# A change to a kernel

A Trainium2 kernel in raw Bass. Each change is traced through the code before it is run; then its result is given, and at the end why.

## The inputs

From the reference program:

~~~python
D_MODEL = 2048
BATCH = 1
SEQ = 256
DEPTH = 1
ATTN_WIDTH = D_MODEL // 2
CONV_WIDTH = D_MODEL - ATTN_WIDTH
D_MIX = ATTN_WIDTH + CONV_WIDTH
DIFF_HEAD_DIM = 64
N_DIFF_HEADS = ATTN_WIDTH // (2 * DIFF_HEAD_DIM)
CONV_KERNEL = 31
Q_BLOCK = 128
PEER_HEADS = 8
PEER_KEYS = 128
N_EXPERTS = PEER_KEYS * PEER_KEYS
PEER_TOPK = 16
PEER_KEY_DIM = 256
PEER_TOK_BLOCK = 64
EPS = 1e-6
IN_COLS = 3 * ATTN_WIDTH + 2 * CONV_WIDTH
kernel_name = "hybrid_diffattn_conformer_peer_block"
_drawn_inputs = setup_inputs
def setup_inputs(seed: int = 0) -> dict:
    key = jax.random.key(seed)
    ks = jax.random.split(key, 24)
    D = D_MODEL
    f32 = jnp.float32
    nrm = lambda k, shape, s: jax.random.normal(k, shape, f32) * s
    gain = lambda k, shape: 1.0 + nrm(k, shape, 0.05)
    return {
        "x": nrm(ks[0], (BATCH, SEQ, D), 1.0),
        "c": nrm(ks[1], (BATCH, D), 1.0),
        "w_ada": nrm(ks[2], (DEPTH, D, 6 * D), 0.2 * D ** -0.5),
        "b_ada": nrm(ks[3], (DEPTH, 6 * D), 0.01),
        "g_pre_mix": gain(ks[4], (DEPTH, D)),
        "g_post_mix": gain(ks[5], (DEPTH, D)),
        "g_pre_ffn": gain(ks[6], (DEPTH, D)),
        "g_post_ffn": gain(ks[7], (DEPTH, D)),
        "w_in": nrm(ks[8], (DEPTH, D, IN_COLS), D ** -0.5),
        "lambda_q1": nrm(ks[9], (DEPTH, DIFF_HEAD_DIM), 0.1),
        "lambda_k1": nrm(ks[10], (DEPTH, DIFF_HEAD_DIM), 0.1),
        "lambda_q2": nrm(ks[11], (DEPTH, DIFF_HEAD_DIM), 0.1),
        "lambda_k2": nrm(ks[12], (DEPTH, DIFF_HEAD_DIM), 0.1),
        "g_subln": gain(ks[13], (DEPTH, 2 * DIFF_HEAD_DIM)),
        "conv_w": nrm(ks[14], (DEPTH, CONV_KERNEL, CONV_WIDTH), CONV_KERNEL ** -0.5),
        "conv_b": nrm(ks[15], (DEPTH, CONV_WIDTH), 0.01),
        "conv_ln_g": gain(ks[16], (DEPTH, CONV_WIDTH)),
        "conv_ln_b": nrm(ks[17], (DEPTH, CONV_WIDTH), 0.01),
        "w_out": nrm(ks[18], (DEPTH, D_MIX, D), D_MIX ** -0.5),
        "peer_wq": nrm(ks[19], (DEPTH, D, PEER_HEADS * PEER_KEY_DIM), D ** -0.5),
        "peer_k1": nrm(ks[20], (DEPTH, PEER_KEYS, PEER_KEY_DIM // 2), (PEER_KEY_DIM // 2) ** -0.5),
        "peer_k2": nrm(ks[21], (DEPTH, PEER_KEYS, PEER_KEY_DIM // 2), (PEER_KEY_DIM // 2) ** -0.5),
        "peer_u": nrm(ks[22], (DEPTH, N_EXPERTS, D), D ** -0.5),
        "peer_v": nrm(ks[23], (DEPTH, N_EXPERTS, D), (PEER_HEADS * PEER_TOPK) ** -0.5),
    }
def setup_inputs(seed=0):
    import zlib
    import numpy as np
    out = dict(_drawn_inputs(seed))
    spreads = {}
    factors = {'g_pre_mix': 3.672,
     'g_post_mix': 4.355,
     'g_post_ffn': 8.0,
     'lambda_q1': 8.0,
     'lambda_k1': 8.0,
     'lambda_k2': 31.777,
     'g_subln': 5.113,
     'conv_b': 8.0,
     'conv_ln_g': 5.733,
     'conv_ln_b': 8.0,
     'lambda_q2': 2.778}
    for name, (base, spread) in spreads.items():
        noise = np.random.default_rng([zlib.crc32(name.encode()), seed]).standard_normal(out[name].shape)
        drawn = base * np.exp(spread * noise) if base else spread * noise
        out[name] = __import__('jax').numpy.asarray(drawn.astype(out[name].dtype))
    for name, factor in factors.items():
        out[name] = (out[name] * factor).astype(out[name].dtype)
    return out
~~~

## The kernel

This version passes the check below. Parts that the changes do not touch are left out, as marked.

~~~python
from contextlib import ExitStack
import math
import concourse.bass as bass
from concourse import mybir
P = 128
D = 2048
T = 256
TD = 192
TS = T - TD
SLICES = P // TS
KC = D // P
HEADS = 8
# ... lines 13 to 16 left out
PEER_HEADS = 8
KEYS = 128
TOPK = 16
EPS = 1e-6
LAMBDA_INIT = 0.8 - 0.6 * math.exp(-0.3 * 0)
SCALE = 1.0 / math.sqrt(HEAD_DIM)
SLOPES = [2.0 ** (-8.0 * (h + 1.0) / HEADS) for h in range(HEADS)]
FAR = 1e30
LOWEST = -3e38
# ... lines 26 to 32 left out
EXPERT_BLOCKS = KEYS
def at(i, step, first):
    return first if i is None else i * step + first
class Phase:
    def __init__(self, before, n, per, plain=(), groups=()):
        self.n, self.per, self.plain, self.before, self.groups = n, per, plain, before, groups
# ... lines 39 to 47 left out
    def count(self, j, i, back=0):
# ... lines 49 to 51 left out
PH_WQ = Phase(PH_Q0, BLOCKS // 4 - 1, 8)
PH_UP = Phase(PH_WQ, EXPERT_BLOCKS // 32, 16, groups=tuple(range(22, 30)))
PH_MID = Phase(PH_UP, EXPERT_BLOCKS // 32, 16, groups=(30, 31, 4, 11, 12, 13, 14, 15))
PH_THIRD = Phase(PH_MID, EXPERT_BLOCKS // 32, 16, groups=(5, 6, 7, 8, 9, 10, 16, 17))
PH_LAST = Phase(PH_THIRD, EXPERT_BLOCKS // 32, 16, groups=(0, 1, 2, 3, 18, 19, 20, 21))
PH_DOWN = Phase(PH_LAST, EXPERT_BLOCKS // 8, 16)
U_ORDER = [4 * g + i for ph in (PH_UP, PH_MID, PH_THIRD, PH_LAST) for i in range(4) for g in ph.groups]
# ... lines 59 to 71 left out
B_UP = PH_UP.block
B_END = B_UP + EXPERT_BLOCKS
GROUPS = EXPERT_BLOCKS // 4
ROWS = PEER_HEADS * TOPK // SLICES
TWO_ROWS, SIX_ROWS = (9, 11, 13, 15), (0, 1, 3, 4, 5, 6, 8, 9, 11, 12, 13, 14)
DOTS = {PH_MID: (TWO_ROWS, ()), PH_THIRD: (SIX_ROWS, SIX_ROWS), PH_LAST: (SIX_ROWS, SIX_ROWS)}
LATE_STEPS, LATE_AT = PH_DOWN.n - 2, 9
DOT_ROWS, DOT_STEPS, first, steps = {}, {}, 0, 0
for ph, (peeled, looped) in DOTS.items():
# ... lines 81 to 83 left out
N_DOT_STEPS, EARLY_ROWS = steps, first
assert EARLY_ROWS + LATE_STEPS == ROWS
ROW_BUF = [n % 3 for n in range(EARLY_ROWS)]
ROW_NTH = [ROW_BUF[:n + 1].count(ROW_BUF[n]) for n in range(EARLY_ROWS)]
PUTS_SECOND, PUTS_FIRST = PEER_HEADS * TOPK // 2, PEER_HEADS * TOPK
PUTS = PUTS_SECOND + PUTS_FIRST
HEAD_ROWS = ROWS // PEER_HEADS
PUT_ORDER = [(tt, h, k) for h in range(PEER_HEADS) for tt, picks in ((0, TOPK), (1, TOPK // 2)) for k in range(picks)]
# ... lines 92 to 98 left out
def v_place(step, m):
    return m if step >= FOUR_FROM else m % 2
# ... lines 101 to 107 left out
def build_block(nc, x, c, c_row, w_ada, w_gate_f, b_cols, g_cols, rows, w_front, lambdas, g_subln, conv_w,
                conv_vecs, peer_wq, peer_keys, peer_u, u_rows, peer_v, v_rows, out):
    with ExitStack() as ctx:
        def sb(name, shape, dt=F32):
            return ctx.enter_context(nc.sbuf_tensor(name, shape, dt))
        def sem(name):
            return ctx.enter_context(nc.semaphore(name))
        big = sb("big", [P, KEYS * TD + 3 * D])
# ... lines 116 to 118 left out
        def region(start, *shape):
            n = int(math.prod(shape))
            v = big[:, start:start + n]
            if len(shape) == 2:
                v = v.rearrange("p (a b) -> p a b", b=shape[1])
            if len(shape) == 3:
                v = v.rearrange("p (a b c) -> p a b c", b=shape[1], c=shape[2])
            return v
# ... lines 127 to 154 left out
        diag = region(30464, 2, P)
        ff_tok = region(18432, 2, D)
        squares = region(8192, 8, 512)
        s_all = region(12288, 16, 2 * KEYS)
        rt = 0
        h_twice = region(8192, KC, P)
        h_tok = region(28672, D)
        x_back = region(14336, 2, D)
        f_second = region(12288, D)
        gate_f = region(4096, D)
        st = region(rt, 2, KEYS)
        st2 = region(rt + 256, 2, KEYS)
        cand = region(rt + 512, TOPK, TOPK)
# ... lines 168 to 174 stand in the diff
        gate_sum = region(rt + 1920, 16)
        idx = region(rt + 2048, 2, 16, TOPK)
        idx1, idx2 = idx[:, 0], idx[:, 1]
        put_f = region(rt + 1936, 2, TOPK)
        picked = region(rt + 2560, 3 * SLICES, PEER_HEADS, TOPK // SLICES)
        ix16 = sb("ix16", [P, 2, TOPK], U32)
        pos16 = sb("pos16", [P, 3, TOPK], U32)
        with nc.sbuf_tensor("raw", [P, RING, UNIT], F32) as raw:
            pass
        w_low = sb("w_low", [P, RING, UNIT], F32R)
        with nc.sbuf_tensor("early", [P, 5 * D], F32) as early:
            pass
        a2 = sb("a2", [P, KC * 2 * T], F32R)
        w_hi = sb("w_hi", [P, 2, UNIT], F32R)
# ... lines 189 to 191 left out
        acc_gate = early[:, 4 * D:5 * D]
        pairs = [raw[:, 2 * n:2 * n + 2, :].rearrange("p a b -> p (a b)") for n in range(RING // 2)]
        mod_slots = pairs
        w_slots = [early[:, n * D:(n + 1) * D] for n in range(4)]
        got = [region(24576 + n * D, D) for n in range(2)]
        v_got = [got[0], early[:, 3072:3072 + D], region(0, D), region(D, D)]
        acc = early[:, 3072 + D:3072 + 2 * D]
        highs = [w_hi[:, 0, :], w_hi[:, 1, :], a2[:, 3072 + 2 * D:3072 + 2 * D + UNIT]]
        ones = sb("ones", [P, P])
        ident = sb("ident", [P, P])
        iota = sb("iota", [P, P])
        cT = sb("cT", [P, KC])
        b_col = sb("b_col", [P, 4, KC])
        g_col = sb("g_col", [P, 2, KC])
        macc = sb("macc", [P, 4, KC])
        modc = sb("modc", [P, 4, KC])
        gsub = sb("gsub", [P, 1])
        x_st = sb("x_st", [P, 2])
        o_st = sb("o_st", [P, 4])
        m_ss, m_st = sb("m_ss", [P, 2, 4]), sb("m_st", [P, 2])
        x2_ss, x2_st = sb("x2_ss", [P, 2, 2]), sb("x2_st", [P, 2])
        f_ss, f_st = sb("f_ss", [P, 2, 4]), sb("f_st", [P, 2])
        sel = sb("sel", [P, 2 * P + 2 * PUTS_SECOND + TD])
        put = sel[:, 0:2 * PUTS].rearrange("p (m n) -> p m n", m=2)
        put_at = sel[:, 0:PUTS].bitcast(U32)
        put_gate = sel[:, PUTS:2 * PUTS]
        third = sb("third", [P, D])
        weights_in = [third[:, n * 4 * TD:(n + 1) * 4 * TD].rearrange("p (a t) -> p a t", t=TD) for n in range(2)]
        token = sb("token", [P, 2])
        row_info = sb("row_info", [P, 2, ROWS])
        row_gate, row_ix = row_info[:, 0, :], row_info[:, 1, :].bitcast(U32)
        dots, row_act = sb("dots", [P, ROWS]), sb("row_act", [P, ROWS])
        dots_now = sb("dots_now", [P, len(SIX_ROWS) // 2, 2])
        pair = sel[:, 2 * PUTS:2 * PUTS + TD]
        low = sb("low", [P, TD], F32R)
# ... lines 227 to 232 stand in the diff
        rcp = [tiny[:, 24:28], tiny[:, 28:32]]
        ps = ctx.enter_context(nc.psum_tensor("ps", [P, 8, 512], F32))
        x_saved = nc.dram_tensor("x_saved", (P, 2 * D), F32, kind="Internal").ap()
        gate_saved = nc.dram_tensor("gate_saved", (1, D), F32, kind="Internal").ap()
        weights = nc.dram_tensor("weights", (P, KEYS * TD), F32, kind="Internal").ap()
        weight_elements = weights.rearrange("p (n o) -> (p n) o", o=1)
        landed = [sem(f"landed{j}") for j in range(RING // 2)]
        mod_first = [sem(f"mod_first{j}") for j in range(SLOTS)]
        mod_in = [sem(f"mod_in{j}") for j in range(SLOTS)]
        w_in = [sem(f"w_in{j}") for j in range(SLOTS)]
        mod_used, w_used = sem("mod_used"), sem("w_used")
        c_in, x_in, small_in, bias_in, last_bias_in = (sem("c_in"), sem("x_in"), sem("small_in"), sem("bias_in"),
# ... lines 245 to 250 left out
        vec, s_first = sem("vec"), sem("s_first")
# ... lines 252 to 264 left out
        ln_sum, ln_mean, ln_cent, ln_sq, ln_var, ln_root, ln_n, z_ready = (
            sem("ln_sum"), sem("ln_mean"), sem("ln_cent"), sem("ln_sq"), sem("ln_var"), sem("ln_root"),
            sem("ln_n"), sem("z_ready"))
        gate_sum_ready, gate_made = sem("gate_sum_ready"), sem("gate_made")
        mix_first = sem("mix_first")
        mix_sq, mix_gated, m_var, m_root = sem("mix_sq"), sem("mix_gated"), sem("m_var"), sem("m_root")
        x2_ready, x2_sq, x2_var, x2_root, x2_diag = (sem("x2_ready"), sem("x2_sq"), sem("x2_var"),
                                                     sem("x2_root"), sem("x2_diag"))
        turned_first, h_first = sem("turned_first"), sem("h_first")
        turned, mod_f, h_hi, h_ready = sem("turned"), sem("mod_f"), sem("h_hi"), sem("h_ready")
        h_put = sem("h_put")
        x2_saved, x2_back = sem("x2_saved"), sem("x2_back")
        gate_f_sum, gate_f_made, gate_f_saved, gate_f_back = (sem("gate_f_sum"), sem("gate_f_made"),
# ... lines 278 to 284 stand in the diff
        at_made = sem("at_made")
        twice_made, h_turned, h_tok_made = sem("twice_made"), sem("h_turned"), sem("h_tok_made")
        picked_ready, row_info_in = sem("picked_ready"), sem("row_info_in")
        row_in = [sem(f"row_in{n}") for n in range(3)]
        late_row_in, row_acted = sem("late_row_in"), sem("row_acted")
        v_row_in = [sem(f"v_row_in{n}") for n in range(4)]
        row_used, v_row_used, dots_put, row_gelu, row_act_made = (sem("row_used"), sem("v_row_used"), sem("dots_put"),
                                                                  sem("row_gelu"), sem("row_act_made"))
        pair_made, f_put_act, f_put_dve, f_paired = (sem("pair_made"), sem("f_put_act"), sem("f_put_dve"),
                                                     sem("f_paired"))
        hi_used, ident_put = sem("hi_used"), sem("ident_put")
        summed, low_put = sem("summed"), sem("low_put")
        at_hi, at_lo = sem("at_hi"), sem("at_lo")
# ... lines 298 to 301 left out
        def by_vector(ph, n, i):
            return ph in (PH_LAST, PH_DOWN) or ph is PH_THIRD and (n >= 0 or i is not None)
        def strip_of(ph, n, i):
            if n >= 0:
                return at(i, 1, 4 * ph.groups[n])
            if i is None:
# ... lines 308 to 315 left out
        def high_at(ph, j):
            return highs[HIGH_AT[j]] if ph is PH_DOWN else highs[ph.nth(j) % 2]
        def high_back(ph, j, i):
            return HIGH_BACK[j] if ph is PH_DOWN and (i is not None or j >= 2) else 2
        def late(i):
            return bass.ds(at(i, 1, EARLY_ROWS - 1), 1)
        @block.sync
        def _(sp):
            def bring(ph, i, w, block0=0, after=None):
                for n in range(ph.blocks):
                    block = ph.block + n
                    if block < RING // 2 and i is None:
# ... lines 328 to 330 left out
                    src = w[block0 + n] if i is None else \
                        w[bass.ds(i * ph.blocks + block0 + n, 1)].rearrange("o p n -> (o p) n")
# ... lines 333 to 359 left out
            def weights_group(g, i):
                src = weights[:, bass.ds(at(i, 8 * TD, 4 * TD * g), 4 * TD)]
# ... lines 362 to 402 left out
            for ph, w, block0 in ((PH_UP, peer_u, 0), (PH_MID, peer_u, EXPERT_BLOCKS // 4),
                                  (PH_THIRD, peer_u, EXPERT_BLOCKS // 2), (PH_LAST, peer_u, 3 * EXPERT_BLOCKS // 4)):
                bring(ph, None, w, block0, gate_last if ph is PH_UP else None)
# ... lines 406 to 417 left out
        def _(gp):
# ... lines 419 to 421 left out
            gp.affine_select(out=ident[:, :], in_=ident[:, :], compare_op=ALU.not_equal, fill=1.0, base=0,
                             pattern=[[-1, P]], channel_multiplier=1).then_inc(consts, 1)
            gp.iota(iota[:, :], pattern=[[1, P]], base=0, channel_multiplier=0,
                    allow_small_or_imprecise_dtypes=True).then_inc(consts, 1)
            gp.iota(distm[:, 0:128], pattern=[[-1, 128]], base=0, channel_multiplier=1,
                    allow_small_or_imprecise_dtypes=True).then_inc(pool, 1)
            gp.iota(distm[:, 128:384], pattern=[[-1, 256]], base=128, channel_multiplier=1,
                    allow_small_or_imprecise_dtypes=True).then_inc(pool, 1)
            gp.wait_ge(pool, 3)
            gp.affine_select(out=distm[:, 0:128], in_=distm[:, 0:128], compare_op=ALU.is_ge, fill=FAR, base=0,
                             pattern=[[-1, 128]], channel_multiplier=1).then_inc(consts, 1)
            gp.affine_select(out=distm[:, 128:384], in_=distm[:, 128:384], compare_op=ALU.is_ge, fill=FAR,
                             base=128, pattern=[[-1, 256]], channel_multiplier=1).then_inc(consts, 1)
            gp.memset(upad[:, :, 0:PAD], 0.0).then_inc(consts, 1)
            gp.memset(weights_in[0][:, :, :], 0.0).then_inc(zeros_made, 1)
            for tt in range(2):
                gp.iota(token[:, tt:tt + 1], pattern=[[0, 1]], base=tt * P, channel_multiplier=1,
# ... lines 439 to 449 left out
            def gather(n, table, where, done):
                gp.indirect_dma_start(where, None, table, bass.IndirectOffsetOnAxis(ap=row_ix[:, n:n + 1], axis=0))\
                    .then_inc(done, 16)
            def put_weights(n):
# ... lines 454 to 456 left out
                if k == 0 and tt == 0:
                    gp.wait_ge(sel_ready, 2 * (h + 1))
                elif k == 0:
                    gp.wait_ge(put_in, 16 * SLICES * (h + 1))
                if k == 0 and h:
                    gp.wait_ge(weights_put[tt], 16 * h * (TOPK // SLICES if tt else TOPK))
                c = h * (TOPK // SLICES) + k if tt else PUTS_SECOND + h * TOPK + k
                gp.indirect_dma_start(weight_elements, bass.IndirectOffsetOnAxis(ap=put_at[:, c:c + 1], axis=0),
# ... lines 465 to 479 left out
            def v_row(step, m):
                n, place = V_PER * step + m, v_place(step, m)
# ... lines 482 to 486 left out
                elif step == FOUR_FROM and place >= 2:
                    gp.wait_ge(at_lo, 3 * (place - 1))
                else:
                    gp.wait_ge(v_row_used, n - (3 if step > FOUR_FROM else 1))
                gather(n, v_rows, v_got[place], v_row_in[place])
            gp.wait_ge(row_info_in, 16 * SLICES * PEER_HEADS)
            for step in range(PH_DOWN.n):
                for m in range(V_PER):
                    if 1 <= step <= LATE_STEPS and m == (2 if step > FOUR_FROM else 0):
                        late_row(EARLY_ROWS + step - 1)
                    v_row(step, m)
        @block.scalar
        def _(act):
# ... lines 500 to 510 left out
            act.activation(tiny[:, 5:6], ones[:, 0:1], ACT.Sqrt).then_inc(x_root, 1)
# ... lines 512 to 521 left out
            for b in range(8):
                act.wait_ge(xn_ready, b + 1)
                act.activation(hT[:, 2 * b:2 * b + 2, :].rearrange("p a b -> p (a b)"), ps[:, b, :], ACT.Copy)\
                    .then_inc(xn_put, 1)
            for k in range(KC):
                act.wait_ge(xn_put, k // 2 + 1)
                act.wait_ge(mod_made, k + 1)
                act.activation(hT[:, k, :], hT[:, k, :], ACT.Identity, bias=modc[:, 0, k:k + 1],
                               scale=modc[:, 1, k:k + 1]).then_inc(h_made_first, 1)
# ... lines 531 to 537 left out
            def put_qk(p, j):
# ... lines 539 to 542 left out
                act.activation(qk[:, QK_BLOCKS * (p % 2) + j, :], ps[:, e % 2, 0:T], ACT.Copy).then_inc(qk_evac, 1)
            def put_v(p):
# ... lines 545 to 547 left out
                act.activation(v_tok[:, p % 2, :, :].rearrange("p a b -> p (a b)"), ps[:, 4, :], ACT.Copy)\
                    .then_inc(v_evac, 1)
            def exps(h):
                act.wait_ge(neg_max, h + 1)
                for m in range(2):
                    for qb, (a, b) in enumerate(((0, 128), (128, 384))):
                        done = act.activation(probs[:, h % 2, m, a:b], probs[:, h % 2, m, a:b], ACT.Exp,
                                              bias=mx[h % 2][:, 2 * m + qb:2 * m + qb + 1], scale=SCALE,
                                              accum_out=sums[h % 2][:, 2 * m + qb:2 * m + qb + 1])
                done.then_inc(exp_done, 1)
            def put_aT(h):
# ... lines 559 to 561 left out
                act.activation(aT[:, h % 2, :], ps[:, 6, 0:384], ACT.Copy).then_inc(aT_copied, 1)
# ... lines 563 to 571 left out
            def head_norm(p):
# ... lines 573 to 575 left out
                for col in range(4):
                    done = act.activation(o_n[:, col // 2, (col % 2) * P:(col % 2 + 1) * P],
                                          ps[:, 7, col * P:(col + 1) * P], ACT.Copy, scale=o_st[:, col:col + 1])
                done.then_inc(on_ready, 1)
            def put_y(p):
                act.wait_ge(oT_ready, p + 1)
                act.activation(yT[:, 2 * p:2 * p + 2, :].rearrange("p a b -> p (a b)"), ps[:, 6, :], ACT.Copy,
                               scale=gsub[:, 0:1]).then_inc(y_ready, 1)
            act.dma_start(g_row, rows[2, :].partition_broadcast(P)).then_inc(g_row_in, 16)
            for p in range(PAIRS):
# ... lines 586 to 600 left out
                else:
                    act.wait_ge(lam_dots, 2)
                    act.activation(lam_exp, lam_sum, ACT.Exp).then_inc(lam_e, 1)
# ... lines 604 to 613 left out
            for ch in range(CONV_CHUNKS):
                act.wait_ge(ln_n, 1 + ch // 4)
                act.activation(convT[:, ch, :], convT[:, ch, :], ACT.Silu, bias=conv_v[:, 2, ch:ch + 1],
                               scale=conv_v[:, 1, ch:ch + 1]).then_inc(z_ready, 1)
# ... lines 618 to 645 left out
            def hi(ph, j, i):
# ... lines 647 to 651 left out
                if h >= 2 or i is not None:
                    back = high_back(ph, j, i)
                    act.wait_ge(hi_used, ph.count(j, i, back))
                    act.wait_ge(lo_ready, ph.count(j, i, back))
                act.activation(high_at(ph, j), raw[:, s % RING, :], ACT.Copy).then_inc(hi_ready, 1)
# ... lines 657 to 663 left out
            def first_half(k):
                act.wait_ge(turned_first, k + 1)
                act.activation(h_full[:, k, 0:P], turned_chunk(k)[:, 0:P], ACT.Identity, bias=modc[:, 2, k:k + 1],
                               scale=modc[:, 3, k:k + 1]).then_inc(h_first, 1)
# ... lines 668 to 694 left out
            act.dma_start(x_saved, x_tok.rearrange("p a b -> p (a b)")).then_inc(x2_saved, 16)
            act.wait_ge(w_used, N_W)
            def high_chunk(k):
                act.wait_ge(turned, k + 1)
                cols = slice(P if k < FIRST_PLAIN else 0, T)
                act.activation(h_full[:, k, cols], turned_chunk(k)[:, cols], ACT.Identity, bias=modc[:, 2, k:k + 1],
                               scale=modc[:, 3, k:k + 1]).then_inc(h_put, 1)
                act.wait_ge(h_put, k + 1)
                act.activation(a_hi[:, k, :], h_full[:, k, :], ACT.Copy).then_inc(h_hi, 1)
# ... lines 704 to 710 left out
            def put_q(blk):
                bank = (MIX_SECOND + MIX_FIRST)[blk // 2]
                act.activation(qT[:, blk, :], ps[:, bank, (blk % 2) * T:(blk % 2 + 1) * T], ACT.Copy)\
                    .then_inc(gemm_evac, 1)
            def copy_scores(k):
                act.wait_ge(sc_ready, k + 1)
                act.activation(s_all[:, 2 * k:2 * k + 2, :],
                               ps[:, MIX_SECOND[k % 4], :].rearrange("p (a b) -> p a b", a=2), ACT.Copy)\
                    .then_inc(sc_copied, 1)
            act.activation(ident_r[:, :], ident[:, :], ACT.Copy).then_inc(ident_put, 1)
# ... lines 721 to 728 left out
            for j in range(2):
                hi(PH_UP, j, None)
            act.wait_ge(split_used, 2 * KC)
            for blk in range(8, BLOCKS):
                put_q(blk)
            def whole(b0, i, per):
                act.wait_ge(split_used, at(i, 2 * per, 2 * b0 + 2))
            def put_low(b0, i, per):
                act.wait_ge(split_used, at(i, 2 * per, 2 * b0 + 2))
                act.activation(low[:, :], ps[:, b0 % 2, TD:2 * TD], ACT.Copy).then_inc(low_put, 1)
            def gelu(ph, n, i):
                act.wait_ge(summed, at(i, ph.blocks, ph.block + n - B_UP + 1))
                place = strip_of(ph, n, i)
                strip = routed_v[:, bass.ds(place, 1), :].rearrange("p o t -> p (o t)")
# ... lines 743 to 751 stand in the diff
                k = TOPK // SLICES
                dst = put[n * TS:(n + 1) * TS, :, bass.ds(at(i, k, k * b), k)]
                src = picked[0:TS, 3 * n:3 * n + 2, bass.ds(at(i, 1, b), 1), :].rearrange("p m o k -> p m (o k)")
                act.dma_start(dst, src).then_inc(put_in, 16)
            def row_head(b, n, i):
                k = TOPK // SLICES
                dst = row_info[n * TS:(n + 1) * TS, :, bass.ds(at(i, k, k * b), k)]
                src = picked[TS:P, 3 * n + 1:3 * n + 3, bass.ds(at(i, 1, b), 1), :].rearrange("p m o k -> p m (o k)")
                act.dma_start(dst, src).then_inc(row_info_in, 16)
            def pair_steps(j, b, i):
                if j == 1:
                    pair_exp(b, i)
# ... lines 764 to 766 left out
                    row_head(b, j - 8, i)
                if j == 13:
                    act.wait_ge(put_in, at(i, 16 * SLICES, 16 * SLICES * (b + 1)))
                    act.wait_ge(row_info_in, at(i, 16 * SLICES, 16 * SLICES * (b + 1)))
            def up_unit(ph, j, i, first=False):
                hi(ph, j, i)
                m, per = j // 2, ph.blocks
                if j % 2 and not (first and m == 0):
                    put_low(ph.block + m - 1, i, per)
                if first and m < 2:
                    return
                if j % 2 == 0:
                    gelu(ph, m - 2, i)
# ... lines 780 to 787 stand in the diff
                if j == 6:
                    for n in range(2):
                        act.activation(h_twice[:, :, n * TS:(n + 1) * TS], h_full[:, :, TD:T], ACT.Copy)\
                            .then_inc(twice_made, 1)
                if j == 11:
                    act.wait_ge(gate_f_made, 4)
                    act.dma_start(gate_saved, gate_row[0:1, :]).then_inc(gate_f_saved, 16)
                if j == 14:
                    for g in range(4):
                        act.wait_ge(h_turned, g + 1)
                        act.activation(h_tok[:, g * 512:(g + 1) * 512], ps[:, 4 + g, :], ACT.Copy)\
# ... lines 799 to 815 stand in the diff
            with act.Fori(1, PH_THIRD.n) as i:
                for j in range(PH_THIRD.per):
                    up_unit(PH_THIRD, j, i)
            for j in range(PH_LAST.per):
                if j == 2:
                    act.wait_ge(sel_ready, 2 * PEER_HEADS)
                up_unit(PH_LAST, j, None)
            with act.Fori(1, PH_LAST.n) as i:
                for j in range(PH_LAST.per):
                    up_unit(PH_LAST, j, i)
            def high_group(g, i, made):
                act.wait_ge(at_made, made)
                b = 4 * (g % 2)
                act.activation(a_down[:, b:b + 4, P:P + TD], routed_v[:, bass.ds(at(i, 8, 4 * g), 4), :], ACT.Copy)\
                    .then_inc(at_hi, 1)
            def down(i, last=False):
                for j in range(PH_DOWN.per):
                    if i is not None or j >= 2:
# ... lines 834 to 837 left out
                    if j == 14 and i is not None and not last:
# ... lines 839 to 853 left out
            def put_pairs(b):
                act.wait_ge(split_used, PH_DOWN.s_end - 1 + b // 6)
                act.activation(f_second[:, (b - 4) * 512:(b - 3) * 512], ps[:, b, :], ACT.Copy).then_inc(f_put_act, 1)
# ... lines 857 to 866 left out
            act.activation(tiny[:, 5:6], ones[:, 0:1], ACT.Sqrt).then_inc(x_root, 1)
# ... lines 868 to 880 left out
        def _(pe):
# ... lines 882 to 885 left out
            def product(ph, n, i, ahead=None):
                b = ph.block + n
                if i is None and b < B_UP + 2:
# ... lines 889 to 891 left out
                for half in range(2):
                    if half and (b > B_UP or i is not None) and not by_vector(ph, n - 1, i):
# ... lines 894 to 904 left out
                    pe.wait_ge(hi_ready, ph.count(j, i))
# ... lines 906 to 911 left out
                    pe.wait_ge(lo_ready, ph.count(j, i))
# ... lines 913 to 1158 left out
            def ahead_up(u, i):
                if u == 6:
                    pe.wait_ge(sc_copied, 8)
# ... lines 1162 to 1174 left out
            for n in range(PH_UP.blocks):
                product(PH_UP, n, None, ahead=ahead_up)
                if n == 0:
                    pe.wait_ge(gemm_evac, BLOCKS)
                    pe.wait_ge(sc_copied, 4)
                    for k in range(4, 8):
                        expert_scores(k)
            with pe.Fori(1, PH_UP.n) as i:
                for n in range(PH_UP.blocks):
                    product(PH_UP, n, i)
            for n in range(PH_MID.blocks):
                product(PH_MID, n, None)
            with pe.Fori(1, PH_MID.n) as i:
                for n in range(PH_MID.blocks):
                    product(PH_MID, n, i)
# ... lines 1190 to 1195 left out
            def down(i):
                for j in range(PH_DOWN.per):
# ... lines 1198 to 1200 left out
                    pe.wait_ge(hi_ready, PH_DOWN.count(j, i))
                    first, low, second = (a_down[:, blk, P:2 * P], a_down[:, blk, 0:P], a_down[:, blk, 2 * P:3 * P])
                    high, lower = high_at(PH_DOWN, j), w_low[:, j % RING]
                    for m, (tt, a, w) in enumerate(((0, first, high), (0, low, high), (1, second, high),
                                                    (0, first, lower), (1, second, lower))):
                        if m == 3:
                            done.then_inc(hi_used, 1)
                            pe.wait_ge(lo_ready, PH_DOWN.count(j, i))
                        for n in range(2):
                            done = pe.matmul(ps[:, 4 * tt + 2 * (j % 2) + n, :], a, w[:, n * 512:(n + 1) * 512],
                                             start=i is None and blk == 0 and m in (0, 2), stop=False,
# ... lines 1212 to 1230 left out
        def _(dve):
            count = [0]
            def link(ins):
                count[0] += 1
                ins.then_inc(vec, 1)
                dve.wait_ge(vec, count[0])
            def bcast_t(v, n=KC):
                return v[:, None, :].to_broadcast([P, n, T])
            def lo(ph, j, i):
                s = ph.s + j
                if j not in ph.plain:
                    dve.wait_ge(hi_ready, ph.count(j, i))
                    dve.tensor_tensor(w_low[:, s % RING, :], raw[:, s % RING, :], high_at(ph, j).bitcast(F32),
                                      ALU.subtract).then_inc(lo_ready, 1)
                if j % 2 and by_vector(ph, j // 2 - 1, i) and ph is not PH_DOWN:
# ... lines 1246 to 1248 left out
            def sum_block(ph, n, i):
                dve.wait_ge(low_put, at(i, ph.blocks, ph.block + n - B_UP + 1))
                dve.tensor_tensor(routed_v[:, bass.ds(strip_of(ph, n, i), 1), :].rearrange("p o t -> p (o t)"),
                                  ps[:, (ph.block + n) % 2, 0:TD], low_read, ALU.add).then_inc(summed, 1)
            def dots_at(ph, j, i):
                halves = DOTS[ph][0 if i is None else 1]
# ... lines 1255 to 1257 left out
                row = DOT_ROWS[ph] + (len(DOTS[ph][0]) // 2 if i is not None else 0)
                first = row - (per if i is not None else 0)
                buf, cols, steps = ROW_BUF[row + n], slice(half * UNIT, (half + 1) * UNIT), DOT_STEPS[ph]
                in_loop = per // len(set(ROW_BUF[row:row + per]))
                if half == 0:
                    dve.wait_ge(row_in[buf], at(i, 16 * in_loop, 16 * (ROW_NTH[row + n] - (in_loop if i is not None else 0))))
                if n == 0 and half == 0:
                    if steps < 0 or steps == 0 and i is None:
# ... lines 1266 to 1273 left out
                if j == halves[-1]:
                    many = len(halves) // 2
                    dve.wait_ge(row_used, at(i, per, first + many))
                    dve.tensor_tensor(dots[:, bass.ds(at(i, per, first), many)], dots_now[:, 0:many, 0],
# ... lines 1278 to 1333 left out
            def conv_taps(a, b):
                for step in range(a, b):
                    ch, j = 2 * (step // (2 * TAPS)) + step % 2, step % (2 * TAPS) // 2
# ... lines 1337 to 1339 left out
                    else:
                        dve.wait_ge(tap, step - 1)
# ... lines 1342 to 1394 left out
            link(dve.tensor_tensor(neg_lam, lam_exp[:, 1:2], lam_exp[:, 0:1], ALU.subtract))
# ... lines 1396 to 1423 left out
            dve.tensor_tensor(convT, convT, bcast_t(stat[:, 0, :], 8), ALU.subtract).then_inc(ln_cent, 1)
# ... lines 1425 to 1478 left out
            def variance(st, done):
                dve.tensor_scalar(st, st, 1.0 / D, EPS, ALU.mult, ALU.add).then_inc(done, 1)
# ... lines 1481 to 1513 left out
            x2_diagonal(1)
            def low_chunk(k):
                dve.wait_ge(h_put, k + 1)
                dve.wait_ge(h_hi, k + 1)
                dve.tensor_tensor(a_lo[:, k, :], h_full[:, k, :], a_hi[:, k, :].bitcast(F32), ALU.subtract)\
                    .then_inc(h_ready, 1)
            for k in range(FIRST_PLAIN):
                low_chunk(k)
            for u in range(FIRST_PLAIN, KC):
                wq_lo(u)
                low_chunk(u)
                gate_f_step(u - 4)
# ... lines 1526 to 1539 stand in the diff
                second = ph is PH_UP and i is None and q == 1
                def lo_first(n):
                    if not early:
                        lo(ph, j0 + n, i)
                if early:
                    dve.wait_ge(x2_saved, 16)
                    dve.wait_ge(zeros_made, 3)
                    for n in range(4):
# ... lines 1548 to 1556 stand in the diff
                lo_first(1)
                if second:
                    gate_row_out()
                for half in range(2):
                    dve.max_index(ix16[:, half, 0:8], v16[:, half, 0:8], st[:, half, :])
                    d = dve.match_replace(st2[:, half, :], v16[:, half, 0:8], st[:, half, :], LOWEST)
                chain(d, True)
                lo_first(2)
                if q == 0 and (ph is PH_MID or i is not None):
                    pair_gates(PH_UP.n - 1 if ph is PH_MID else -1, i)
                for half in range(2):
                    d = dve.max(v16[:, half, 8:16], st2[:, half, :])
                chain(d, True)
# ... lines 1570 to 1595 stand in the diff
                                        ALU.add))
                assert step[0] == CHAIN_STEPS
            def pair_gates(b, i):
                def sel_link(ins, step):
                    ins.then_inc(sel_step, 1)
                    dve.wait_ge(sel_step, at(i, 3, 3 * b + step))
                def by_slice(v):
                    return v.rearrange("p o (n k) -> p (o n) k", n=SLICES)
                heads, second = bass.ds(at(i, 2, 2 * b), 2), bass.ds(at(i, 2, 2 * b + 1), 1)
                new = bass.ds(at(i, TOPK, PUTS_SECOND + TOPK * b), TOPK)
                at_now, gate_now, row_now = (
                    picked.rearrange("p (n m) h k -> p m h n k", m=3)[:, m, bass.ds(at(i, 1, b), 1)]
                    .rearrange("p o n k -> p (o n) k") for m in range(3))
                dve.wait_ge(gate_exp, at(i, 1, b + 1))
                sel_link(dve.tensor_reduce(gate_sum[:, 0:2], gates[:, heads, :], AXX, ALU.add), 1)
                sel_link(dve.reciprocal(gate_sum[:, 0:2], gate_sum[:, 0:2]), 2)
                dve.tensor_scalar(put_gate[:, new], gates[:, bass.ds(at(i, 2, 2 * b), 1), :]
                                  .rearrange("p o k -> p (o k)"), gate_sum[:, 0:1], None, ALU.mult).then_inc(sel_ready, 1)
                dve.tensor_scalar(gate_now, by_slice(gates[:, second, :]), gate_sum[:, 1:2], None, ALU.mult)\
                    .then_inc(picked_ready, 1)
                sel_link(dve.scalar_tensor_tensor(put_f, idx1[:, heads, :], float(KEYS), idx2[:, heads, :], ALU.mult,
                                                  ALU.add), 3)
                dve.tensor_scalar(put_at[:, new], put_f[:, 0, :], float(TD), token[:, 0:1], ALU.mult, ALU.add)\
                    .then_inc(sel_ready, 1)
                dve.tensor_scalar(at_now.bitcast(U32), by_slice(put_f[:, 1:2, :]), float(TD), token[:, 1:2], ALU.mult,
                                  ALU.add).then_inc(picked_ready, 1)
                dve.tensor_copy(row_now.bitcast(U32), by_slice(put_f[:, 1:2, :])).then_inc(picked_ready, 1)
            def gate_row_out():
                dve.wait_ge(gate_f_sum, 1)
                dve.wait_ge(g_row_in, 32)
                for g in range(4):
                    cols = slice(g * 512, (g + 1) * 512)
# ... lines 1628 to 1641 stand in the diff
                for j in range(ph.per):
                    if ph is PH_THIRD and j == 3:
                        pair_gates(PEER_HEADS - 1, None)
                    lo(ph, j, None)
                with dve.Fori(1, ph.n) as i:
                    for j in range(ph.per):
                        lo(ph, j, i)
            def make_group(g, i, back):
                dve.wait_ge(weights_back[g % 2], back)
                dst = routed_v[:, bass.ds(at(i, 8, 4 * g), 4), :]
                dve.tensor_tensor(dst, dst, weights_in[g % 2][:, :, :], ALU.mult).then_inc(at_made, 1)
            def low_group(g, i):
                dve.wait_ge(at_hi, at(i, 2, g + 1))
                b = 4 * (g % 2)
                blocks = bass.ds(at(i, 8, 4 * g), 4)
                dve.tensor_tensor(a_down[:, b:b + 4, 0:P], routed_v[:, blocks, 0:P],
                                  a_down[:, b:b + 4, P:2 * P].bitcast(F32), ALU.subtract)
                dve.tensor_tensor(a_down[:, b:b + 4, P + TD:2 * TD], routed_v[:, blocks, P:TD],
                                  a_down[:, b:b + 4, 2 * P:P + TD].bitcast(F32), ALU.subtract).then_inc(at_lo, 1)
            def down(i, four=False, last=False):
                for j in range(PH_DOWN.per):
# ... lines 1663 to 1667 left out
                    if i is not None or j >= 2:
                        lo(PH_DOWN, j, i)
                    if j == 1 and i is not None:
                        dve.wait_ge(row_acted, at(i, 1, 0))
                    if j == LATE_AT and i is not None and not last:
                        late_dot(i)
                    if j == 15 and i is not None and not last:
                        late_act(i)
                    sums_at = SUMS_AT if i is not None else SUMS_FIRST
# ... lines 1677 to 1686 left out
            def add_row(m, i, four):
# ... lines 1688 to 1693 left out
                if i is None and n == 0:
                    d = dve.tensor_scalar(acc[:, cols], v_got[0][:, cols], row_act[:, 0:1], None, ALU.mult)
                else:
                    dve.wait_ge(v_row_used, at(i, 4, n))
                    d = dve.scalar_tensor_tensor(acc[:, cols], v_got[place][:, cols], row_act[:, bass.ds(at(i, 4, n), 1)],
# ... lines 1699 to 1711 left out
            dve.wait_ge(row_info_in, 16 * SLICES * PEER_HEADS)
            early = slice(0, EARLY_ROWS)
            dve.tensor_tensor(row_act[:, early], dots[:, early], row_gate[:, early], ALU.mult).then_inc(row_acted, 1)
# ... lines 1715 to 1739 left out
            def finish_tile(tt):
                dve.wait_ge(f_root, tt + 1)
                link(dve.reciprocal(f_st[:, tt:tt + 1], f_st[:, tt:tt + 1]))
                dve.wait_ge(f_gated, 4 * tt + 4)
                for n in range(2):
                    half = slice(n * UNIT, (n + 1) * UNIT)
                    dve.scalar_tensor_tensor(ff_tok[:, tt, half], ff_tok[:, tt, half], f_st[:, tt:tt + 1],
                                             x_back[:, tt, half], ALU.mult, ALU.add).then_inc(out_ready, 1)
            f_variance(0)
            f_gate(1, 0)
            dve.wait_ge(x2_back, 16)
            finish_tile(0)
            for g in range(1, 4):
# ... lines 1753 to 1759 stand in the diff
    import numpy as np
    import concourse.bacc as bacc
    from concourse.bass_utils import run_bass_kernel_spmd
    def columns(v):
        return np.asarray(v).reshape(-1, P).T
    def blocks(w):
        w = np.asarray(w)
        return w.reshape(KC, P, -1, P).transpose(2, 1, 0, 3).reshape(-1, P, D)
    ada = np.asarray(w_ada)[0].reshape(KC, P, 6, D)
    def by_column(group):
        return ada[:, :, group, :].reshape(D, D).T.reshape(KC, P, D)
    b = np.asarray(b_ada)[0].reshape(6, D)
    w = np.asarray(w_in[0])
    n_qkv = 3 * D // 2
    heads = blocks(w[:, :D])
    qkv = []
    for p in range(PAIRS):
        v = w[:, D + p * T:D + (p + 1) * T].reshape(2, KC // 2, P, T).transpose(0, 2, 1, 3).reshape(2, P, D)
        qkv += [heads[2 * p], heads[2 * p + 1], heads[8 + 2 * p], heads[9 + 2 * p], v[0], v[1]]
# ... lines 1779 to 1814 left out
~~~

## The check

Each version is built for the chip and then run in the instruction-level simulator with its race detector on. The run must end, and the outputs must be finite and agree with the reference within bounds. A version can fail by a data race, a semaphore race, a deadlock, NaN or inf, wrong values, a read of memory that it has not written, or a refusal by the build. The simulator fills memory that was never written with NaN and refuses most reads of bytes that still belong to an earlier tile.

## Change 1, to the kernel above

~~~diff
--- before.py
+++ after.py
@@ -168,7 +168,7 @@
         cand2 = region(rt + 768, TOPK * TOPK)
         picks = region(rt + 1024, 2, TOPK, TOPK)
         v16 = region(rt + 1536, 2, TOPK)
-        top16 = region(rt + 1568, TOPK)
+        top16 = region(rt + 1968, 2, TOPK)
         ix16f = region(rt + 1584, 2, TOPK)
         pos_f = region(rt + 1616, 2, TOPK)
         gates = region(rt + 1664, 16, TOPK)
@@ -227,6 +227,7 @@
         low_read = low[:, :].bitcast(F32)
         ident_r = sb("ident_r", [P, P], F32R)
         tiny = sb("tiny", [P, 32])
+        top_minus = sb("top_minus", [P, 2])
         lam_sum, lam_exp, neg_lam = tiny[:, 0:2], tiny[:, 2:4], tiny[:, 4:5]
         mx = [tiny[:, 8:12], tiny[:, 12:16]]
         sums = [tiny[:, 16:20], tiny[:, 20:24]]
@@ -278,7 +279,8 @@
                                                               sem("gate_f_saved"), sem("gate_f_back"))
         sc_ready, sc_copied = sem("sc_ready"), sem("sc_copied")
         gate_f_in = (sem("gate_f_in0"), sem("gate_f_in1"))
-        gate_in, gate_exp, sel_ready, sel_step = sem("gate_in"), sem("gate_exp"), sem("sel_ready"), sem("sel_step")
+        route, st_put, ix_put, top_neg = sem("route"), sem("st_put"), sem("ix_put"), sem("top_neg")
+        gate_exp, sel_ready, sel_step = sem("gate_exp"), sem("sel_ready"), sem("sel_step")
         zeros_made, weights_zero, put_in = sem("zeros_made"), sem("weights_zero"), sem("put_in")
         weights_put = (sem("weights_put0"), sem("weights_put1"))
         weights_back = (sem("weights_back0"), sem("weights_back1"))
@@ -743,9 +745,33 @@
                 act.activation(strip, strip if by_vector(ph, n, i) else ps[:, (ph.block + n) % 2, 0:TD], ACT.Gelu)\
                     .then_inc(gemm_evac, 1)
             def pair_exp(b, i):
-                act.wait_ge(gate_in, at(i, 2, 2 * b + 2))
-                heads = gates[:, bass.ds(at(i, 2, 2 * b), 2), :]
-                act.activation(heads, heads, ACT.Exp).then_inc(gate_exp, 1)
+                act.wait_ge(route, at(i, 2 * CHAIN_STEPS, (2 * b + 1) * CHAIN_STEPS + 7))
+                act.activation(top_minus[:, :], top16[:, :, 0], ACT.Copy, scale=-1.0).then_inc(top_neg, 1)
+                act.wait_ge(top_neg, at(i, 1, b + 1))
+                for q in range(2):
+                    done = act.activation(gates[:, bass.ds(at(i, 2, 2 * b + q), 1), :].rearrange("p o n -> p (o n)"),
+                                          top16[:, q, :], ACT.Exp, bias=top_minus[:, q:q + 1])
+                done.then_inc(gate_exp, 1)
+            def put_scores(r, i):
+                act.wait_ge(sc_copied, 4 if i is None and r < 2 else 8)
+                if i is None and r == 0:
+                    act.wait_ge(x2_saved, 16)
+                if i is not None or r:
+                    act.wait_ge(route, at(i, 2 * CHAIN_STEPS, (r - 1) * CHAIN_STEPS + 2))
+                act.activation(st.rearrange("p a b -> p (a b)"),
+                               s_all[:, bass.ds(at(i, 2, r), 1), :].rearrange("p o n -> p (o n)"), ACT.Copy)\
+                    .then_inc(st_put, 1)
+            def put_index(r, i):
+                act.wait_ge(route, at(i, 2 * CHAIN_STEPS, r * CHAIN_STEPS + 4))
+                if i is not None or r:
+                    act.wait_ge(route, at(i, 2 * CHAIN_STEPS, r * CHAIN_STEPS))
+                act.activation(ix16f, ix16[:, :, :], ACT.Copy).then_inc(ix_put, 1)
+            def route_steps(ph, j, i):
+                r = (0 if ph is PH_UP else PEER_HEADS) + j // 8
+                if j % 8 == 0:
+                    put_scores(r, i)
+                if j % 8 == 6:
+                    put_index(r, i)
             def pack_head(b, n, i):
                 if n == 0:
                     act.wait_ge(picked_ready, at(i, 3, 3 * b + 3))
@@ -780,8 +806,12 @@
             for j in range(PH_UP.per):
                 if j == 10:
                     act.wait_ge(gate_f_sum, 1)
+                if j % 8 == 0:
+                    route_steps(PH_UP, j, None)
                 if j >= 2:
                     up_unit(PH_UP, j, None, first=True)
+                if j % 8:
+                    route_steps(PH_UP, j, None)
                 if j == 3:
                     for n in range(4, 8):
                         copy_scores(n)
@@ -799,17 +829,29 @@
                             .then_inc(h_tok_made, 1)
             with act.Fori(1, PH_UP.n) as i:
                 for j in range(PH_UP.per):
+                    if j % 8 == 0:
+                        route_steps(PH_UP, j, i)
                     up_unit(PH_UP, j, i)
                     pair_steps(j, -1, i)
+                    if j % 8:
+                        route_steps(PH_UP, j, i)
             for j in range(PH_MID.per):
+                if j % 8 == 0:
+                    route_steps(PH_MID, j, None)
                 up_unit(PH_MID, j, None)
                 if j == 2:
                     act.wait_ge(x2_saved, 16)
                 pair_steps(j, PH_UP.n - 1, None)
+                if j % 8:
+                    route_steps(PH_MID, j, None)
             with act.Fori(1, PH_MID.n) as i:
                 for j in range(PH_MID.per):
+                    if j % 8 == 0:
+                        route_steps(PH_MID, j, i)
                     up_unit(PH_MID, j, i)
                     pair_steps(j, PH_UP.n - 1, i)
+                    if j % 8:
+                        route_steps(PH_MID, j, i)
             for j in range(PH_THIRD.per):
                 up_unit(PH_THIRD, j, None)
                 pair_steps(j, PEER_HEADS - 1, None)
@@ -1526,14 +1568,14 @@
             for u in range(KC, 2 * KC):
                 wq_lo(u)
                 gate_f_step(u - 4)
-            def experts(ph, q, i, base, row0):
+            def experts(ph, q, i, row0):
                 r = at(i, 2, q + row0)
                 j0 = q * (ph.per // 2)
                 step = [0]
                 def chain(ins, before_max=False):
                     step[0] += 1
-                    ins.then_inc(vec, 1)
-                    dve.wait_ge(vec, at(i, 2 * CHAIN_STEPS, base + q * CHAIN_STEPS + step[0]))
+                    ins.then_inc(route, 1)
+                    dve.wait_ge(route, at(i, 2 * CHAIN_STEPS, (row0 + q) * CHAIN_STEPS + step[0]))
                     if before_max:
                         dve.memset(tiny[:, 7:8], 0.0)
                 early = ph is PH_UP and i is None and q == 0
@@ -1548,9 +1590,8 @@
                         lo(PH_UP, n, None)
                         gate_f_step(2 * KC - 4 + n)
                 lo_first(0)
-                dve.wait_ge(sc_copied, 4 if early else 8)
-                chain(dve.tensor_copy(st.rearrange("p a b -> p (a b)"),
-                                      s_all[:, bass.ds(r, 1), :].rearrange("p o n -> p (o n)")), True)
+                dve.wait_ge(st_put, at(i, 2, row0 + q + 1))
+                dve.memset(tiny[:, 7:8], 0.0)
                 for half in range(2):
                     d = dve.max(v16[:, half, 0:8], st[:, half, :])
                 chain(d, True)
@@ -1570,26 +1611,26 @@
                 for half in range(2):
                     dve.max_index(ix16[:, half, 8:16], v16[:, half, 8:16], st2[:, half, :])
                 lo_first(3)
+                if q == 0 and (i is not None or row0):
+                    dve.wait_ge(gate_exp, at(i, 1, row0 // 2))
                 chain(dve.tensor_tensor(cand, v16[:, 0, :].unsqueeze(2).to_broadcast([P, TOPK, TOPK]),
                                         v16[:, 1, None, :].to_broadcast([P, TOPK, TOPK]), ALU.add), True)
                 flat = cand.rearrange("p a b -> p (a b)")
-                chain(dve.max(top16[:, 0:8], flat), True)
+                chain(dve.max(top16[:, q, 0:8], flat), True)
                 lo(ph, j0 + 4, i)
-                dve.max_index(pos16[:, 0, 0:8], top16[:, 0:8], flat)
-                chain(dve.match_replace(cand2, top16[:, 0:8], flat, LOWEST), True)
-                chain(dve.max(top16[:, 8:16], cand2), True)
+                dve.max_index(pos16[:, 0, 0:8], top16[:, q, 0:8], flat)
+                chain(dve.match_replace(cand2, top16[:, q, 0:8], flat, LOWEST), True)
+                chain(dve.max(top16[:, q, 8:16], cand2), True)
                 lo(ph, j0 + 5, i)
-                chain(dve.max_index(pos16[:, 0, 8:16], top16[:, 8:16], cand2))
+                chain(dve.max_index(pos16[:, 0, 8:16], top16[:, q, 8:16], cand2))
                 dve.tensor_scalar(pos16[:, 1, :], pos16[:, 0, :], 4, None, ALU.logical_shift_right)
-                dve.tensor_copy(ix16f, ix16[:, :, :])
-                dve.tensor_scalar(gates[:, bass.ds(r, 1), :].rearrange("p o n -> p (o n)"), top16, top16[:, 0:1],
-                                  None, ALU.subtract).then_inc(gate_in, 1)
                 chain(dve.tensor_scalar(pos16[:, 2, :], pos16[:, 0, :], 15, None, ALU.bitwise_and))
                 chain(dve.tensor_copy(pos_f, pos16[:, 1:3, :]))
                 lo(ph, j0 + 6, i)
                 chain(dve.tensor_tensor(picks, pos_f.unsqueeze(3).to_broadcast([P, 2, TOPK, TOPK]),
                                         iota[:, None, None, 0:TOPK].to_broadcast([P, 2, TOPK, TOPK]), ALU.is_equal))
                 lo(ph, j0 + 7, i)
+                dve.wait_ge(ix_put, at(i, 2, row0 + q + 1))
                 chain(dve.tensor_tensor(picks, picks, ix16f[:, :, None, :].to_broadcast([P, 2, TOPK, TOPK]),
                                         ALU.mult))
                 chain(dve.tensor_reduce(idx[:, :, bass.ds(r, 1), :].rearrange("p m o n -> p m (o n)"), picks, AXX,
@@ -1628,14 +1669,12 @@
                     dve.tensor_tensor(gate_row[:, cols], ps[:, 4 + g, :], g_row[:, cols], ALU.mult)\
                         .then_inc(gate_f_made, 1)
             def all_experts(ph, row0):
-                base = count[0]
                 for q in range(2):
-                    experts(ph, q, None, base, row0)
+                    experts(ph, q, None, row0)
                 with dve.Fori(1, ph.n) as i:
                     for q in range(2):
-                        experts(ph, q, i, base, row0)
-                count[0] = base + 2 * ph.n * CHAIN_STEPS
-                dve.wait_ge(vec, count[0])
+                        experts(ph, q, i, row0)
+                dve.wait_ge(route, (row0 + 2 * ph.n) * CHAIN_STEPS)
             all_experts(PH_UP, 0)
             all_experts(PH_MID, PEER_HEADS)
             for ph in (PH_THIRD, PH_LAST):
@@ -1753,7 +1792,7 @@
                 f_gate(1, g)
             f_variance(1)
             finish_tile(1)
-CHAIN_STEPS = 14
+CHAIN_STEPS = 13
 def kernel(x, c, w_ada, b_ada, g_pre_mix, g_post_mix, g_pre_ffn, g_post_ffn, w_in, lambda_q1, lambda_k1,
            lambda_q2, lambda_k2, g_subln, conv_w, conv_b, conv_ln_g, conv_ln_b, w_out, peer_wq, peer_k1,
            peer_k2, peer_u, peer_v):
~~~

### Trace

1. The hunks, in order.
   - `top16` moves from rt+1568 (16 words) to rt+1968 with shape 2×16.
   - `top_minus` [P,2] is a new SBUF tensor.
   - Semaphores: `gate_in` goes; `route`, `st_put`, `ix_put` and `top_neg` come.
   - ACT: `pair_exp` is rewritten. `put_scores` (writes `st` from `s_all`), `put_index` (writes `ix16f` from `ix16`) and `route_steps` are new, called at j%8 of 0 and 6 in PH_UP and PH_MID.
   - DVE `experts`: the chain counts on `route`, the two copies and the subtract leave, `top16` is indexed by q, and waits on `st_put`, `gate_exp` and `ix_put` are added.
   - `all_experts` drops `base` and the `vec` bookkeeping; CHAIN_STEPS goes from 14 to 13.

2. Does the new `top16` overlap a neighbour? It spans words 1968 to 2000. `gates` is 1664–1920, `gate_sum` 1920–1936, `put_f` 1936–1968, and `idx` starts at 2048. `ix16f` 1584–1616 and `pos_f` 1616–1648 are untouched. The range meets its neighbours without crossing them.

3. Space: `top_minus` takes 8 bytes per partition before padding. RING is in left-out lines, so no total can be formed. The growth is small. Three more semaphores in total likewise cannot be summed against the 256 on the core, of which some are reserved.

4. Is 13 the number of chained steps? max v16 is 1, match_replace 2, second max 3, cand 4, max top16 5, match_replace 6, max 7, max_index 8, bitwise_and 9, pos_f 10, is_equal 11, mult 12, reduce 13. The assertion `step[0] == CHAIN_STEPS` holds. Round R (row0+q, plus 2 per trip) reaches 13R+step, which is `at(i, 26, (row0 + q)*13 + step)`. The closing waits are 8·13=104 and 16·13=208. Only DVE increments `route`, so no other increment can meet a threshold. `vec` loses exactly the increments that `count[0]` loses, so a later `link` still agrees.

5. `st` now crosses engines. DVE waits `st_put` ≥ R+1 before the first max: 1 and 2 peeled; 3 and 4 at i=1; PH_MID peeled 9; last round 16. ACT issues one `put_scores` per round in that order. For overwriting, ACT waits (r−1)·13+2. At i=1, r=0 that is 26−13+2=15, round 1 step 2. `st` is read by max, by `max_index(ix16[:, half, 0:8]…)`, and by the match_replace that carries step 2. No later step reads `st`: the second max and the second `max_index` read `st2`. DVE is strict FIFO by the Trainium skill's queue description, and the last reader carries the increment, so the overwrite comes after the reads.

6. What stood under `st` before round 0? The old copy followed DVE's `dve.wait_ge(x2_saved, 16)`; the new ACT write has its own `act.wait_ge(x2_saved, 16)` for r=0. The region's earlier definition is in left-out lines. The saved `x_tok` tile must be read out by DMA before reuse, and `high_chunk` on ACT already waited `turned` for every chunk, so the transpose chain is behind ACT as well. Nothing printed reads words 0–256 after that point.

7. Is `s_all` ready? `copy_scores(k)` writes rows 2k and 2k+1. Rounds 0 and 1 need row 0 and row 1, both from copy 0, so a threshold of 4 covers them; later rounds wait 8. The copies 4–7 sit at j==3 of PH_UP, before the r=1 call at j=8. Copies 0–3 must precede the loop, since no printed line inside it makes them; that site is left out. PE's `pe.wait_ge(sc_copied, 4)` after block 0 agrees with this.

8. `ix16f`: ACT waits 13r+4. Both halves of `max_index(ix16[:, half, 8:16]…)` precede step 4 in DVE's FIFO, and the earlier 0:8 parts precede step 2. The previous round's reader of `ix16f` is step 12, below 13r, so the write waits for it. DVE reads after `ix_put` ≥ R+1, placed before step 12. Next round's overwriting of `ix16` comes after that same wait. The U32 input is converted by a Copy into an F32 view, and key indices below 128 are exact. The Trainium skill gives bf16 and fp32 as ACTIVATE operands working with any table, and any dtype for ScalarE reads of PSUM; it does not refuse an integer SBUF input.

9. `pair_exp`: pair b needs round 2b+1 step 7, which writes `top16[:, 1, 8:16]`; q=0 finished a round earlier. At i=1, b=−1 the threshold is 26−13+7=20, that is 13+7. In PH_MID peeled, b=3 gives 98; in PH_THIRD peeled, b=7 gives 202, below 208. The Copy with `scale=-1.0` writes both maxima, and `top_neg` waits b+1: i in the PH_UP loop, 4 in PH_MID peeled, 8 at the end. Exp then computes exp(x − max), the former value. `gate_exp` still rises once per pair, after the second half, FIFO.

10. Could the next pair overwrite `top16` early? DVE waits `gate_exp` ≥ at(i,1,row0//2) before step 4 of q=0: 1 at i=1, 4 at PH_MID peeled, 7 at its last trip. These are the counts after the preceding pair's Exp. q=1's half follows in DVE order. `top_minus` is overwritten only after a `route` value that lies beyond that same wait, so it is ordered too.

11. Cycles between the engines. In a looped trip ACT runs put_scores(j=0), hi 0, hi 1, pair_exp, hi 2 onward. pair_exp needs step 7 of the former round, which needs only lo 12 of the former trip. `hi` of 0 and 1 need lo 14 and 15, and DVE gets there with hi 14 and 15 already issued; the `ix_put` wait follows lo 15, and its put_index at j=14 precedes ACT's j=15. DVE's new `gate_exp` wait follows lo 3 at the latest; ACT has issued pair_exp at j=1, before hi 3, so it is served. `pair_gates` already waited for the same value a little earlier in the round.

12. put_index at j=6 needs step 4, which needs hi 3 at most. up_unit(6) needs lo 4 (back 2), which follows step 5 and does not need `ix_put`. DVE's lo 7 needs hi 7, issued right after put_index. In the peeled PH_UP, DVE first does lo 0–3; ACT's put_scores at j=0 waits on no DVE step, and hi 2 and hi 3 follow it. At j=14, step 4 of round 1 needs lo 11 and `gate_row_out`; the j==10 and j==11 waits are met by work that needs only hi 9 or earlier. No cycle appears.

13. Later users of these words: PH_LAST strips of groups 0–3 are written by DVE through `sum_block`, after `pair_gates(PEER_HEADS - 1, None)` waited `gate_exp` 8, so ACT's last reads of `top16` and writes of `gates` are behind. ACT's last `s_all` read is behind DVE's `st_put` ≥ 16, so strips over it in PH_THIRD are ordered.

14. Removed waits: `gate_in` had only `pair_exp` as reader. The removed `chain` after the score copy is replaced by the `st_put` wait, with the `tiny` memset kept before max.

15. Weighing: no fault was met. The riskiest new access is ACT's write to `st` while DVE works one round behind; `act.wait_ge(route, at(i, 2 * CHAIN_STEPS, (r - 1) * CHAIN_STEPS + 2))` with DVE's `st_put` wait closes it. What remains open is the unseen space total, the earlier tenant of words 0–256, and the integer input to ACT. The forecast is a pass.

Verdict before the run: it passes the check (chance of passing: 82 in 100).

### Result

The version passed the check. It also gave the right result on a Trainium2 chip.

## Why change 1 passed

A near version failed with a data race:

~~~text
RaceCondition: Single-core race (core 0)
WRITE(big) without proper synchronization with prior op READ(big) that updates x2_saved to 16, but this WRITE only waited on x2_saved >= 0. The prior op is SDMA packets on HWDGE queue of Activation (qActDynamicHW) engines 0,1,2,3,4,5,6,7,8,9,10,11,12,13,14,15 (#11 on engine 0).
Prior Instruction I-2502 : ACT DMACopy out=[dt.float32@x_saved_set:[[4096, 128], [1, 4096]]] in=[dt.float32@big_set:[[30720, 128], [1, 4096]]] queue=qActDynamicHW mode=Copy oob_is_err=True cce_op=AluOpType.bypass single_packet=False ant_dge_precooked=True  update:S[x2_saved]+=16
[cut]
~~~

From that version to this one:

~~~diff
--- before.py
+++ after.py
@@ -755,4 +755,6 @@
             def put_scores(r, i):
                 act.wait_ge(sc_copied, 4 if i is None and r < 2 else 8)
+                if i is None and r == 0:
+                    act.wait_ge(x2_saved, 16)
                 if i is not None or r:
                     act.wait_ge(route, at(i, 2 * CHAIN_STEPS, (r - 1) * CHAIN_STEPS + 2))
@@ -1590,4 +1592,5 @@
                 lo_first(0)
                 dve.wait_ge(st_put, at(i, 2, row0 + q + 1))
+                dve.memset(tiny[:, 7:8], 0.0)
                 for half in range(2):
                     d = dve.max(v16[:, half, 0:8], st[:, half, :])
@@ -1609,9 +1612,9 @@
                     dve.max_index(ix16[:, half, 8:16], v16[:, half, 8:16], st2[:, half, :])
                 lo_first(3)
+                if q == 0 and (i is not None or row0):
+                    dve.wait_ge(gate_exp, at(i, 1, row0 // 2))
                 chain(dve.tensor_tensor(cand, v16[:, 0, :].unsqueeze(2).to_broadcast([P, TOPK, TOPK]),
                                         v16[:, 1, None, :].to_broadcast([P, TOPK, TOPK]), ALU.add), True)
                 flat = cand.rearrange("p a b -> p (a b)")
-                if q == 0 and (i is not None or row0):
-                    dve.wait_ge(gate_exp, at(i, 1, row0 // 2))
                 chain(dve.max(top16[:, q, 0:8], flat), True)
                 lo(ph, j0 + 4, i)
~~~

The easiest place to break was the first write to `st`. `st = region(rt, 2, KEYS)` with `rt = 0` is the first 256 words of `big`, and the saved residual is read out of `big` by `act.dma_start(x_saved, …).then_inc(x2_saved, 16)`. The message shows that DMA reading 4096 words per 30720-word row with no offset printed.

Before the change, DVE wrote `st` behind its own `dve.wait_ge(x2_saved, 16)` under `if early:`. The change moves the write to ACT, where that wait orders nothing. ACT issued the DMA itself, but issuing is not completion: the Trainium skill's DMA page makes the full 16 the sign that the transfer is done. The line that holds it is `if i is None and r == 0:` with `act.wait_ge(x2_saved, 16)`.

The near version lacks it, and its run reports a WRITE of `big` that "only waited on x2_saved >= 0". The message does not name the writer; likely it is the `put_scores` copy. The moved `gate_exp` wait is no part of this: the same value is already waited for in `pair_gates`.

Later rounds reuse `st` behind `route` at (r−1)·13+2, after the last `st` reader, and DVE reads behind `st_put`.

The trace in hindsight. Step 6 decided it: it set the ACT write against `act.wait_ge(x2_saved, 16)`. Step 15 instead ranked the `route` wait for `st` as the riskiest place; the near run broke at the x2_saved wait.

One false step. Step 6: "Nothing printed reads words 0–256 after that point"; DVE reads `st` there each round (`dve.max(v16[:, half, 0:8], st[:, half, :])`), and `v_got[2]` is `region(0, D)`.

Recounted and right: 13 chain steps; 104 and 208; 15; 20, 98 and 202; `gate_exp` 1, 4, 7.

Settled by the result: the space total and the U32 input to ACT (step 8), on simulator and chip. Step 7's copies 0–3 and step 6's earlier tenant rested on left-out lines.

To carry over. When a write to a reused region moves to another engine, check that the new engine is ordered after the completion of the region's earlier reader, for example by its own wait or by a signal that follows such a wait, even if that engine issued the reading DMA.
